# A change to a kernel

A Trainium2 kernel in raw Bass. Each change is traced through the code before it is run; then its result is given, and at the end why.

## The inputs

From the reference program:

~~~python
D_MODEL = 1024
BATCH = 1
SEQ = 256
DEPTH = 2
CHUNK = 64
RMS_EPS = 1e-6
CONV_WIDTH = D_MODEL // 2
SHORT_CONV_K = 3
SB_HEADS = 8
SB_HEAD_DIM = 64
SB_WIDTH = SB_HEADS * SB_HEAD_DIM
Q_BLOCK = 128
EVEN_PROJ = 3 * CONV_WIDTH + 3 * SB_WIDTH
EVEN_MIX = CONV_WIDTH + SB_WIDTH
D_INNER = 2 * D_MODEL
SSM_HEAD_DIM = 64
SSM_HEADS = D_INNER // SSM_HEAD_DIM
SSM_GROUPS = 8
SSM_HPG = SSM_HEADS // SSM_GROUPS
SSM_STATE = 128
SSM_CONV_K = 4
SSM_CONV_DIM = D_INNER + 2 * SSM_GROUPS * SSM_STATE
ODD_PROJ = D_INNER + SSM_CONV_DIM + SSM_HEADS
N_EXPERT_GROUPS = 4
EXPERTS_PER_GROUP = 8
N_EXPERTS = N_EXPERT_GROUPS * EXPERTS_PER_GROUP
TOP_K_EXPERT = 2
EXPERT_FF = 512
MOE_BLOCK = 256
kernel_name = 'hybrid_conv_stickbreak_ssd_hmoe'
~~~

The reference program's inputs, by name, type and shape:

~~~text
x: float32 [1, 256, 1024]
even_w_in: float32 [1, 1024, 3072]
even_conv_w: float32 [1, 3, 512]
even_w_out: float32 [1, 1024, 1024]
odd_in_proj: float32 [1, 1024, 6176]
odd_conv_w: float32 [1, 4, 4096]
odd_conv_b: float32 [1, 4096]
odd_dt_bias: float32 [1, 32]
odd_a_log: float32 [1, 32]
odd_d_skip: float32 [1, 32]
odd_norm_w: float32 [1, 2048]
odd_out_proj: float32 [1, 2048, 1024]
norm_mix: float32 [2, 1024]
norm_ffn: float32 [2, 1024]
router_g_w: float32 [2, 1024, 4]
router_g_b: float32 [2, 4]
router_e_w: float32 [2, 4, 1024, 8]
router_e_b: float32 [2, 4, 8]
expert_w_gate: float32 [2, 32, 1024, 512]
expert_w_up: float32 [2, 32, 1024, 512]
expert_w_down: float32 [2, 32, 512, 1024]
final_norm: float32 [1024]
~~~

## The kernel

This version passes the check below. Parts that the changes do not touch are left out, as marked.

~~~python
from contextlib import ExitStack, contextmanager
import concourse.bass as bass
from concourse import mybir
F32 = mybir.dt.float32
BF16 = mybir.dt.bfloat16
I32 = mybir.dt.int32
ALU = mybir.AluOpType
ACT = mybir.ActivationFunctionType
AX = mybir.AxisListType.X
P = 128
D = 1024
KC = D // P
TT = 2
SEQ = TT * P
EVEN_UNITS = 4
ODD_UNITS = 8
HPG = 4
HD = 64
HEADS = 32
XB0, BB0, CB0 = 2048, 4096, 5120
DT0 = 6144
NE = 32
NG = 4
EPG = 8
FF = 512
CAP = 32
MAXB = SEQ // CAP
EPS = 1e-6
BIG = 1.0e30
ds = bass.ds
class Chain:
    def __init__(self, eng, sem, base=0):
        self.eng, self.sem, self.base, self.n = eng, sem, base, 0
    def link(self, ins):
        ins.then_inc(self.sem, 1)
        self.n += 1
        self.eng.wait_ge(self.sem, self.base + self.n)
    @contextmanager
    def loop(self, start, end, per):
        first = self.base + self.n
        with self.eng.Fori(start, end) as i:
            self.base, self.n = (i - start) * per + first, 0
            yield i
            assert self.n == per, (self.n, per)
        self.base, self.n = first + (end - start) * per, 0
SEMS = """
# ... lines 47 to 57 left out
z1_done z1_exp z1_silu x1_done x1_tap x1_conv x1_exp x1_silu bc_done bc_tap bc_conv bc_exp bc_silu
gsel_done csrow_done seg_done decay_done cb_done decay_used xst_done xdt_done y_done yz_done yss_done yms_done yguess mix1_done
logits route_d route_e mask_done ranks table_done pos_t pg_done
prep_sel b_done g4_done gath_done xs_done gu_done gexp h_done ht_done ht_copied dn_done y_copied comb_done
ov_sel ov_b ov_x ov_gu ov_exp ov_h ov_ht ov_htc ov_dn ov_yc ov_done
""".split()
def trunk_program(nc, x, even_w_in, even_conv_w, even_w_out, odd_in_proj, odd_conv_w, odd_conv_b,
# ... lines 65 to 67 left out
    with ExitStack() as ctx:
        def sb(name, shape, dt=F32):
            return ctx.enter_context(nc.sbuf_tensor(name, shape, dt))
        def ps(name, shape):
            return ctx.enter_context(nc.psum_tensor(name, shape, F32))
        S = {n: ctx.enter_context(nc.semaphore(n)) for n in SEMS}
        h = sb("h", [P, TT, D])
        hs = sb("hs", [P, TT, KC, P])
        hnT = sb("hnT", [P, KC, SEQ])
        w_gu = [sb(f"w_gu{s}", [P, 2, KC, FF]) for s in range(2)]
        w_dn = [sb(f"w_dn{s}", [P, FF // P, D]) for s in range(2)]
        w_c = [sb(f"w_c{j}", [P, KC, 2, P]) for j in range(3)]
        w_o = sb("w_o", [P, 2, D])
        ident = sb("ident", [P, P])
# ... lines 82 to 86 left out
        iota = sb("iota", [P, NE])
        slot_id = sb("slot_id", [P, 1])
        descend = sb("descend", [P, NE])
        one_c = sb("one_c", [P, 1])
# ... lines 91 to 93 left out
        nffn = sb("nffn", [P, 2, KC])
# ... lines 95 to 106 left out
        table = sb("table", [1, 2 * (NE + 1)], I32)
        ARENA = 11400
        arena = sb("arena", [P, ARENA])
        def carve():
            at = [0]
            def take(*shape, rows=P):
                n = 1
                for k in shape:
                    n *= k
                v = arena[0:rows, at[0]:at[0] + n]
                at[0] += n
                assert at[0] <= ARENA, at[0]
                if len(shape) == 2:
                    v = v.rearrange("p (a b) -> p a b", a=shape[0])
                if len(shape) == 3:
                    v = v.rearrange("p (a b c) -> p a b c", a=shape[0], b=shape[1])
                return v
            return take
        take = carve()
# ... lines 126 to 132 left out
        take = carve()
        mix1 = [take(2, SEQ) for _ in range(2)]
        ez = take(2, SEQ)
# ... lines 136 to 138 left out
        cv, ecv = take(2, SEQ), take(2, SEQ)
# ... lines 140 to 146 left out
        dtv, dta, csn = (take(TT, HEADS) for _ in range(3))
        w0, dtw = take(HEADS), take(HEADS)
        take = carve()
        pos = take(TT, NE + 1)
        gates = take(TT, NE)
        mask = take(TT, NE)
        lg = take(TT, NG + NE)
# ... lines 154 to 156 left out
        cnt = take(2 * NE + 8)
        PG = take(2 * SEQ, rows=NE)
        sel = take(P, rows=NE)
        Ssel = [take(TT, CAP) for _ in range(2)]
        G4 = [take(SEQ) for _ in range(2)]
        xs = [take(KC, CAP) for _ in range(2)]
        eg, hb, hT = take(P), take(P), take(P)
        ysb = [take(256) for _ in range(2)]
        o_sel = take(P, rows=NE)
        o_S, o_G4, o_xs = take(TT, CAP), take(SEQ), take(KC, CAP)
# ... lines 167 to 172 left out
        pa, pb, wa, wb = (ps(n, [P, 512]) for n in ("pa", "pb", "wa", "wb"))
        BANKS = [pa, pb, wa, wb]
        pa2, pb2 = (b[:, :].rearrange("p (a b) -> p a b", a=2) for b in (pa, pb))
        B_ps = pa
        XG = pb[:, 0:256].rearrange("p (k s) -> p k s", k=KC)
        Y_ps = wb[:, 256:512]
        GU = [wa[:, 256 * s:256 * s + 256].rearrange("p (g n) -> p g n", g=2) for s in range(2)]
        HT_ps = wb[:, 0:P]
        w_in_e = even_w_in[0].rearrange("(p k) (b m) -> p k b m", k=KC, b=6)
# ... lines 182 to 186 left out
        block = ctx.enter_context(nc.Block())
        @block.sync
        def _(sp_):
            def chunks_even(u):
                if u:
                    sp_.wait_ge(S["gc_hid"], u)
                sp_.dma_start(w_c[0][:, :, :, :], w_in_e[:, :, 1:3, P * u:P * u + P]).then_inc(S["c0_in"], 16)
                if u:
                    sp_.wait_ge(S["gb_q"], u)
                sp_.dma_start(w_c[1][:, :, :, :], w_in_e[:, :, 0:4:3, P * u:P * u + P]).then_inc(S["c1_in"], 16)
                if u:
                    sp_.wait_ge(S["k_v"], u)
                sp_.dma_start(w_c[2][:, :, :, :], w_in_e[:, :, 4:6, P * u:P * u + P]).then_inc(S["c2_in"], 16)
            def rows_even(u):
                if u:
                    sp_.wait_ge(S["oproj"], u)
                a = w_out_e[P * u:P * u + P]
                sp_.dma_start(w_o[:, :, :], a).then_inc(S["wo_in"], 16)
            def chunks_odd(g, first=False):
                sp_.wait_ge(S["gc_hid"], EVEN_UNITS) if first else sp_.wait_ge(S["z1_done"], g)
                sp_.dma_start(w_c[0][:, :, :, :].rearrange("p k a b -> p k (a b)"),
                              w_in_o[:, :, ds(g * 256, 256)]).then_inc(S["c0_in"], 16)
                sp_.wait_ge(S["gb_q"], EVEN_UNITS) if first else sp_.wait_ge(S["x1_done"], g)
                sp_.dma_start(w_c[1][:, :, :, :].rearrange("p k a b -> p k (a b)"),
                              w_in_o[:, :, ds(g * 256 + XB0, 256)]).then_inc(S["c1_in"], 16)
                sp_.wait_ge(S["k_v"], EVEN_UNITS) if first else sp_.wait_ge(S["bc_done"], g)
                bc = w_in_o[:, :, BB0:DT0].rearrange("p k (a n) -> p k a n", a=2)
                sp_.dma_start(w_c[2][:, :, :, :], bc[:, :, :, ds(g * P, P)]).then_inc(S["c2_in"], 16)
            def rows_odd(g):
                sp_.wait_ge(S["oproj"], g + EVEN_UNITS)
                sp_.dma_start(w_o[:, :, :], w_out_o[:, ds(g * 2, 2), :]).then_inc(S["wo_in"], 16)
            def expert(l, e, s, free=True):
                if free:
                    sp_.wait_ge(S["dn_done"], e + (NE * l - 1))
                    n = sp_.value_load(table[0:1, ds(e + ((NE + 1) * l - 1), 1)], min_val=0, max_val=2 * NE)
                    sp_.wait_ge(S["ov_done"], n + 1)
                g, u, d = (w[l, ds(e, 1), :, :] for w in (expert_w_gate, expert_w_up, expert_w_down))
                gu, dn = (S["gu_in0"], S["gu_in1"])[s], (S["dn_in0"], S["dn_in1"])[s]
                sp_.dma_start(w_gu[s][:, 0], g.rearrange("a (p k) f -> p (a k) f", k=KC)).then_inc(gu, 16)
                sp_.dma_start(w_gu[s][:, 1], u.rearrange("a (p k) f -> p (a k) f", k=KC)).then_inc(gu, 16)
                sp_.dma_start(w_dn[s][:, :, :], d.rearrange("a (j p) n -> p (a j) n", p=P)).then_inc(dn, 16)
            def expert_first(l, s):
                if l:
                    sp_.wait_ge(S["dn_done"], NE * l - 1 + s)
                    n = sp_.value_load(table[0:1, (NE + 1) * l - 2 + s:(NE + 1) * l - 1 + s], min_val=0, max_val=2 * NE)
                    sp_.wait_ge(S["ov_done"], n + 1)
                expert(l, s, s, free=False)
            chunks_even(0)
            rows_even(0)
            chunks_even(1)
            for s in range(2):
                expert_first(0, s)
            for u in range(1, EVEN_UNITS):
                rows_even(u)
                if u + 1 < EVEN_UNITS:
                    chunks_even(u + 1)
            chunks_odd(0, first=True)
            rows_odd(0)
            sp_.wait_ge(S["table_done"], 1)
            with sp_.Fori(1, NE // 2) as i:
                for s in range(2):
                    expert(0, i * 2 + s, s)
            for s in range(2):
                expert_first(1, s)
            with sp_.Fori(1, ODD_UNITS) as g:
                chunks_odd(g)
                rows_odd(g)
            sp_.wait_ge(S["table_done"], 2)
            with sp_.Fori(1, NE // 2) as i:
                for s in range(2):
                    expert(1, i * 2 + s, s)
            sp_.wait_ge(S["h_next"], 5)
            sp_.dma_start(out_d, y_out).then_inc(S["out_stored"], 16)
            sp_.wait_ge(S["out_stored"], 16)
# ... lines 261 to 290 left out
        def _(act):
            chain = Chain(act, S["act_chain"])
            def af(*a, **k):
                return nc.scalar.activation(*a, **k)
# ... lines 295 to 315 left out
            def norm(n, wcol):
                if n == 0:
                    act.wait_ge(S["x_in"], 16)
                else:
                    act.wait_ge(S["h_next"], n)
                for t in range(TT):
                    ins = af(junk[:, :], h[:, t, :], ACT.Square, accum_out=st[:, 0, t:t + 1])
                    if t == 0:
                        chain.link(ins)
                ins.then_inc(S["sum_sq"], 1)
                act.wait_ge(S["mean_sq"], n + 1)
                chain.link(af(st[:, 2, :], st[:, 1, :], ACT.Ln))
                af(st[:, 3, :], st[:, 2, :], ACT.Exp, scale=-0.5).then_inc(S["rstd_guess"], 1)
                if wcol is None:
                    return
                act.wait_ge(S["hs_dve"], 2 * n + 1)
                af(hs[:, 1, :, :], h[:, 1, :].rearrange("p (q k) -> p k q", k=KC), ACT.Identity,
                   scale=st[:, 4, 1:2]).then_inc(S["hs_act"], 1)
                for b in (2, 3):
                    act.wait_ge(S["hs_t"], 4 * n + b + 1)
                    for j in range(2):
                        k = 2 * b + j
                        af(hnT[:, k, :], BANKS[b][:, 256 * j:256 * j + 256], ACT.Identity,
                           scale=wcol[:, k:k + 1]).then_inc(S["hnt_act"], 1)
# ... lines 340 to 393 left out
            def overflow(k, s):
                act.wait_ge(S["ov_gu"], k + 1)
                af(o_eg, GU[s][:, 0, :], ACT.Exp, scale=-1.0).then_inc(S["ov_exp"], 1)
                act.wait_ge(S["ov_ht"], k + 1)
                af(o_hT, HT_ps, ACT.Copy).then_inc(S["ov_htc"], 1)
                act.wait_ge(S["ov_dn"], k + 1)
                af(o_y, Y_ps, ACT.Copy).then_inc(S["ov_yc"], 1)
            def moe(l):
                if l == 0:
                    act.wait_ge(S["par_wr"], 15 * 16)
                norm(2 * l + 1, nffn[:, l, :])
                act.wait_ge(S["route_d"], l + 1)
                if l:
                    act.dma_start(fnorm, final_norm.partition_broadcast(P)).then_inc(S["fnorm_in"], 16)
                af(ee[:, :, 0:5], dd[:, :, 0:5], ACT.Exp).then_inc(S["route_e"], 1)
                act.wait_ge(S["pos_t"], l + 1)
                af(PG, wa[0:NE, :], ACT.Copy).then_inc(S["pg_done"], 1)
                act.wait_ge(S["table_done"], l + 1)
                with act.Fori(0, NE // 2) as i:
                    for s in range(2):
                        e = i * 2 + s
                        expert_block(e + NE * l, s)
                        k0 = act.value_load(table[0:1, ds(e + (NE + 1) * l, 1)], min_val=0, max_val=2 * NE)
                        k1 = act.value_load(table[0:1, ds(e + ((NE + 1) * l + 1), 1)], min_val=0, max_val=2 * NE)
                        with act.If(k0 < k1):
                            with act.Fori(k0, k1) as k:
                                overflow(k, s)
            moe(0)
            def odd_z(g):
                act.wait_ge(S["z1_done"], g + 1)
                af(ez, pa2, ACT.Exp, scale=-1.0).then_inc(S["z1_exp"], 1)
            def first_tap(src, tiles):
                for j, tile in enumerate(tiles):
                    ins = af(cv[:, j, :], src[:, j, :], ACT.Identity, scale=conv_cols[:, ds(tile + 3 * 32, 1)],
                             bias=vec_cols[:, ds(tile, 1)])
                return ins
            def odd_x(g):
                act.wait_ge(S["x1_done"], g + 1)
                if not isinstance(g, int) or g:
                    act.wait_ge(S["bc_silu"], g)
                first_tap(pb2, [g * 2, g * 2 + 1]).then_inc(S["x1_tap"], 1)
                act.wait_ge(S["x1_conv"], g + 1)
                af(ecv, cv, ACT.Exp, scale=-1.0).then_inc(S["x1_exp"], 1)
            def odd_bc(g):
                act.wait_ge(S["bc_done"], g + 1)
                act.wait_ge(S["x1_silu"], g + 1)
                first_tap(pa2, [g + 16, g + 24]).then_inc(S["bc_tap"], 1)
                act.wait_ge(S["bc_conv"], g + 1)
                af(ecv, cv, ACT.Exp, scale=-1.0).then_inc(S["bc_exp"], 1)
            def odd_decay(g):
                act.wait_ge(S["seg_done"], g + 1)
                af(decay[:, 0:2, :, :], decay[:, 0:2, :, :], ACT.Exp)
                af(decay[:, 2, :, :], wb[:, :].rearrange("p (r l) -> p r l", r=HPG), ACT.Exp
                   ).then_inc(S["decay_done"], 1)
            def odd_rstd(g):
                act.wait_ge(S["yms_done"], g + 1)
                chain.link(af(rg, ms, ACT.Ln))
                af(rg, rg, ACT.Exp, scale=-0.5).then_inc(S["yguess"], 1)
# ... lines 452 to 464 left out
            def odd_unit(g, more):
                odd_decay(g)
                if more:
                    odd_z(g + 1)
                    odd_x(g + 1)
                odd_rstd(g)
                if more:
                    odd_bc(g + 1)
            with chain.loop(0, ODD_UNITS - 1, 1) as g:
                odd_unit(g, True)
            odd_unit(ODD_UNITS - 1, False)
            moe(1)
            norm(4, None)
        @block.vector
        def _(dve):
# ... lines 480 to 486 left out
            def norm(n, wcol):
                dve.wait_ge(S["sum_sq"], n + 1)
                v.tensor_scalar(st[:, 1, :], st[:, 0, :], 1.0 / D, EPS, ALU.mult, ALU.add).then_inc(S["mean_sq"], 1)
                dve.wait_ge(S["rstd_guess"], n + 1)
                newton(st[:, 3, :], st[:, 1, :], st[:, 5, :])
                v.tensor_tensor(st[:, 4, :], st[:, 3, :], st[:, 5, :], ALU.mult).then_inc(S["hs_dve"], 1)
                dve.wait_ge(S["hs_dve"], 2 * n + 1)
                if wcol is None:
                    return
                v.tensor_scalar(hs[:, 0, :, :], h[:, 0, :].rearrange("p (q k) -> p k q", k=KC),
                                st[:, 4, 0:1], None, ALU.mult).then_inc(S["hs_dve"], 1)
                for b in (0, 1):
                    dve.wait_ge(S["hs_t"], 4 * n + b + 1)
                    v.tensor_tensor(hnT[:, 2 * b:2 * b + 2, :], BANKS[b][:, :].rearrange("p (a b) -> p a b", a=2),
                                    wcol[:, 2 * b:2 * b + 2].unsqueeze(2).to_broadcast([P, 2, SEQ]),
                                    ALU.mult).then_inc(S["hnt_dve"], 1)
# ... lines 503 to 525 left out
                def tap(k):
                    return vec_cols[:, 48 + 4 * k + u:49 + 4 * k + u]
# ... lines 528 to 534 left out
            def diag(a):
                return a.rearrange("p h (b l) -> p h b l", l=P)
# ... lines 537 to 579 left out
            def bc(a, n):
                return a.unsqueeze(2).to_broadcast([P, TT, n])
            def route(l):
# ... lines 583 to 624 left out
                                     cnt[0:1, 2 * NE:2 * NE + 1], ALU.mult, ALU.add).then_inc(S["table_done"], 1)
                link(v.memset(G4[1], 0.0))
                v.memset(ysb[1], 0.0).then_inc(S["y_copied"], 1)
            def prep_select(e, l, s):
                if isinstance(e, int) and e == 0:
                    link(v.tensor_scalar(sel, ident[0:NE, 0:1].to_broadcast([NE, P]), 1.0, None, ALU.mult))
                else:
                    link(v.tensor_scalar(sel, ident[0:NE, ds(e, 1)].to_broadcast([NE, P]), 1.0, None, ALU.mult))
                v.tensor_tensor(Ssel[s], iota[:, :].unsqueeze(1).to_broadcast([P, TT, CAP]),
                                pos[:, :, ds(e, 1)].to_broadcast([P, TT, CAP]), ALU.is_equal
                                ).then_inc(S["prep_sel"], 1)
            def prep_gates(e, l, s, combine=True):
                dve.wait_ge(S["b_done"], e + (NE + 1) * l + 1)
                if combine:
                    dve.wait_ge(S["comb_done"], e + (NE + 1) * l)
                link(v.tensor_scalar(G4[s], B_ps[:, 0:SEQ], slot_id[:, :], None, ALU.is_equal))
                v.tensor_tensor(G4[s], G4[s], B_ps[:, SEQ:], ALU.mult).then_inc(S["g4_done"], 1)
                dve.wait_ge(S["gath_done"], e + (NE + 1) * l + 1)
                v.tensor_tensor(xs[s], XG, nffn[:, l, :].unsqueeze(2).to_broadcast([P, KC, CAP]), ALU.mult
                                ).then_inc(S["xs_done"], 1)
            def overflow(e, k, l, s):
                oc = Chain(dve, S["ovf_chain"], k * 8)
                dve.wait_ge(S["ov_done"], k + 1)
                oc.link(v.tensor_scalar(o_sel, ident[0:NE, ds(e, 1)].to_broadcast([NE, P]), 1.0, None, ALU.mult))
                v.tensor_tensor(o_S, o_iota.unsqueeze(1).to_broadcast([P, TT, CAP]),
                                pos[:, :, ds(e, 1)].to_broadcast([P, TT, CAP]), ALU.is_equal).then_inc(S["ov_sel"], 1)
                dve.wait_ge(S["ov_b"], k + 1)
                oc.link(v.tensor_scalar(o_G4, B_ps[:, 0:SEQ], o_slot, None, ALU.is_equal))
                oc.link(v.tensor_tensor(o_G4, o_G4, B_ps[:, SEQ:], ALU.mult))
                v.tensor_tensor(o_xs, XG, nffn[:, l, :].unsqueeze(2).to_broadcast([P, KC, CAP]), ALU.mult
                                ).then_inc(S["ov_x"], 1)
                oc.link(v.tensor_scalar(o_iota, o_iota, float(CAP), None, ALU.add))
                oc.link(v.tensor_scalar(o_slot, o_slot, float(CAP), None, ALU.add))
                dve.wait_ge(S["ov_exp"], k + 1)
                oc.link(v.tensor_scalar(o_eg, o_eg, 1.0, None, ALU.add))
                oc.link(v.reciprocal(o_eg, o_eg))
                oc.link(v.tensor_tensor(o_eg, o_eg, GU[s][:, 0, :], ALU.mult))
                v.tensor_tensor(o_h, o_eg, GU[s][:, 1, :], ALU.mult).then_inc(S["ov_h"], 1)
                assert oc.n == 8
            def moe(l):
                if l == 0:
                    dve.wait_ge(S["par_wr"], 15 * 16)
                norm(2 * l + 1, nffn[:, l, :])
                route(l)
                dve.wait_ge(S["pg_done"], l + 1)
                prep_select(0, l, 0)
                prep_gates(0, l, 0, combine=False)
                with chain.loop(0, NE // 2, 2 * 7) as i:
                    for s in range(2):
                        e = i * 2 + s
                        E = e + NE * l
                        prep_select(e + 1, l, 1 - s)
                        dve.wait_ge(S["gexp"], E + 1)
                        link(v.tensor_scalar(eg, eg, 1.0, None, ALU.add))
                        link(v.reciprocal(eg, eg))
                        link(v.tensor_tensor(eg, eg, GU[s][:, 0, :], ALU.mult))
                        v.tensor_tensor(hb, eg, GU[s][:, 1, :], ALU.mult).then_inc(S["h_done"], 1)
                        k0 = dve.value_load(table[0:1, ds(e + (NE + 1) * l, 1)], min_val=0, max_val=2 * NE)
                        k1 = dve.value_load(table[0:1, ds(e + ((NE + 1) * l + 1), 1)], min_val=0, max_val=2 * NE)
                        link(v.tensor_scalar(o_iota, iota[:, :], float(CAP), None, ALU.add))
                        link(v.tensor_scalar(o_slot, slot_id[:, :], float(CAP), None, ALU.add))
                        prep_gates(e + 1, l, 1 - s)
                        with dve.If(k0 < k1):
                            with dve.Fori(k0, k1) as k:
                                overflow(e, k, l, s)
                dve.wait_ge(S["comb_done"], (NE + 1) * (l + 1))
                for c in range(4):
                    a = h[:, :, 256 * c:256 * c + 256]
                    ins = v.tensor_tensor(a, a, acc[:, c, :].rearrange("p (t n) -> p t n", t=TT), ALU.add)
                    if c < 3:
                        link(ins)
                ins.then_inc(S["h_next"], 1)
            moe(0)
            norm(2, nmix[:, 1, :])
            def odd_z(g, p):
                dve.wait_ge(S["z1_exp"], g + 1)
                link(v.tensor_scalar(ez, ez, 1.0, None, ALU.add))
                link(v.reciprocal(ez, ez))
                v.tensor_tensor(sz[p], ez, pa2, ALU.mult).then_inc(S["z1_silu"], 1)
            def taps(src, tiles):
                for m in (1, 2, 3):
                    for j, tile in enumerate(tiles):
                        w = conv_cols[:, ds(tile + (3 - m) * 32, 1)]
                        ins = v.scalar_tensor_tensor(cv[:, j, m:], src[:, j, 0:SEQ - m], w, cv[:, j, m:],
                                                     ALU.mult, ALU.add)
                    if m < 3:
                        link(ins)
                return ins
            def odd_x(g, p):
                dve.wait_ge(S["x1_tap"], g + 1)
                taps(pb2, [g * 2, g * 2 + 1]).then_inc(S["x1_conv"], 1)
                dve.wait_ge(S["x1_exp"], g + 1)
                link(v.tensor_scalar(ecv, ecv, 1.0, None, ALU.add))
                link(v.reciprocal(ecv, ecv))
                v.tensor_tensor(xT[p], cv, ecv, ALU.mult).then_inc(S["x1_silu"], 1)
            def odd_bc(g, p):
                dve.wait_ge(S["bc_tap"], g + 1)
                taps(pa2, [g + 16, g + 24]).then_inc(S["bc_conv"], 1)
                dve.wait_ge(S["bc_exp"], g + 1)
                link(v.tensor_scalar(ecv, ecv, 1.0, None, ALU.add))
                link(v.reciprocal(ecv, ecv))
                v.tensor_tensor(bcT[p], cv, ecv, ALU.mult).then_inc(S["bc_silu"], 1)
            def group_selector(g):
                v.tensor_scalar(gsel, group_of[:, ds(g, 1)].to_broadcast([HEADS, P]), 1.0, None, ALU.mult).then_inc(S["gsel_done"], 1)
# ... lines 729 to 802 left out
                if more:
                    group_selector(g + 1)
                    odd_bc(g + 1, 1 - p)
            with chain.loop(0, (ODD_UNITS - 2) // 2, 2 * 17) as i:
                for p in range(2):
                    odd_unit(i * 2 + p, p, True)
            odd_unit(ODD_UNITS - 2, 0, True)
# ... lines 810 to 821 left out
        def _(pe):
# ... lines 823 to 925 left out
            def route(l):
                transposes(2 * l + 1)
                if l == 0:
                    pe.wait_ge(S["par_wr"], 15 * 16)
                for t in range(TT):
                    for k in range(KC):
                        ins = mm(pa[:, 64 * t:64 * t + NG + NE], hnT[:, k, P * t:P * t + P], wr[:, l, k, :],
                                 start=(k == 0), stop=(k == KC - 1))
                ins.then_inc(S["logits"], 1)
                pe.wait_ge(S["h_next"], 2 * l + 1)
                zero_acc()
                pe.wait_ge(S["mask_done"], 2 * l + 1)
                mm(pb[:, 0:NE], upper[:, :], mask[:, 0, :], start=True, stop=True)
                mm(pb[:, NE:2 * NE], upper[:, :], mask[:, 1, :], start=True, stop=False)
                mm(pb[:, NE:2 * NE], ones[:, :], mask[:, 0, :], start=False, stop=True)
                mm(pb[:, 2 * NE:3 * NE], ones[:, :], mask[:, 0, :], start=True, stop=False)
                mm(pb[:, 2 * NE:3 * NE], ones[:, :], mask[:, 1, :], start=False, stop=True).then_inc(S["ranks"], 1)
                pe.wait_ge(S["mask_done"], 2 * l + 2)
                for t in range(TT):
                    nc.tensor.transpose(wa[0:NE, P * t:P * t + P], pos[:, t, 0:NE], ident[:, :])
                    ins = nc.tensor.transpose(wa[0:NE, SEQ + P * t:SEQ + P * t + P], gates[:, t, :], ident[:, :])
                ins.then_inc(S["pos_t"], 1)
            def gather(selector, slots, done_b=None):
                ins = mm(B_ps[:, :], selector, PG, start=True, stop=True)
                if done_b is not None:
                    ins.then_inc(done_b, 1)
                for k in range(KC):
                    for t in range(TT):
                        ins = mm(XG[:, k, :], hs[:, t, k, :], slots[:, t, :], start=(t == 0), stop=(t == TT - 1))
                return ins
            def prep(e, l, s):
                pe.wait_ge(S["prep_sel"], e + (NE + 1) * l + 1)
                if l or not (isinstance(e, int) and e == 0):
                    pe.wait_ge(S["g4_done"], e + (NE + 1) * l)
                    pe.wait_ge(S["xs_done"], e + (NE + 1) * l)
                gather(sel, Ssel[s], S["b_done"]).then_inc(S["gath_done"], 1)
            def gate_up(xb, s):
                for k in range(KC):
                    for j in range(4):
                        ins = mm(GU[s][32 * j:32 * j + 32, :, :], xb[:, k, :], w_gu[s][:, :, k, P * j:P * j + P],
                                 start=(k == 0), stop=(k == KC - 1))
                return ins
            def down(ht, s):
                for j in range(4):
                    for c in range(4):
                        ins = mm(Y_ps[32 * c:32 * c + 32, :], ht[:, 32 * j:32 * j + 32],
                                 w_dn[s][:, j, 256 * c:256 * c + 256], start=(j == 0), stop=(j == 3))
                return ins
# ... lines 974 to 980 left out
            def overflow(k, E, l, s):
                pe.wait_ge(S["ov_sel"], k + 1)
                pe.wait_ge(S["y_copied"], E + (l + 2))
                gather(o_sel, o_S).then_inc(S["ov_b"], 1)
                pe.wait_ge(S["ov_x"], k + 1)
                gate_up(o_xs, s).then_inc(S["ov_gu"], 1)
                pe.wait_ge(S["ov_h"], k + 1)
                nc.tensor.transpose(HT_ps, o_h, ident[:, :]).then_inc(S["ov_ht"], 1)
                pe.wait_ge(S["ov_htc"], k + 1)
                down(o_hT, s).then_inc(S["ov_dn"], 1)
                pe.wait_ge(S["ov_yc"], k + 1)
                combine(o_G4, o_y).then_inc(S["ov_done"], 1)
            def moe(l):
                route(l)
                pe.wait_ge(S["pg_done"], l + 1)
                pe.wait_ge(S["table_done"], l + 1)
                prep(0, l, 0)
                with pe.Fori(0, NE // 2) as i:
                    for s in range(2):
                        e = i * 2 + s
                        E = e + NE * l
                        pe.wait_ge((S["gu_in0"], S["gu_in1"])[s], i * 32 + (NE // 2 * l + 1) * 32)
                        pe.wait_ge(S["xs_done"], e + (NE + 1) * l + 1)
                        gate_up(xs[s], s).then_inc(S["gu_done"], 1)
                        prep(e + 1, l, 1 - s)
                        pe.wait_ge(S["y_copied"], E + (l + 1))
                        pe.wait_ge(S["h_done"], E + 1)
                        nc.tensor.transpose(HT_ps, hb, ident[:, :]).then_inc(S["ht_done"], 1)
                        combine(G4[1 - s], ysb[1 - s]).then_inc(S["comb_done"], 1)
                        pe.wait_ge((S["dn_in0"], S["dn_in1"])[s], i * 16 + (NE // 2 * l + 1) * 16)
                        pe.wait_ge(S["ht_copied"], E + 1)
                        down(hT, s).then_inc(S["dn_done"], 1)
                        k0 = pe.value_load(table[0:1, ds(e + (NE + 1) * l, 1)], min_val=0, max_val=2 * NE)
                        k1 = pe.value_load(table[0:1, ds(e + ((NE + 1) * l + 1), 1)], min_val=0, max_val=2 * NE)
                        with pe.If(k0 < k1):
                            with pe.Fori(k0, k1) as k:
                                overflow(k, E, l, s)
                pe.wait_ge(S["y_copied"], (NE + 1) * (l + 1))
                combine(G4[1], ysb[1]).then_inc(S["comb_done"], 1)
# ... lines 1020 to 1052 left out
            def odd_c(g):
                project(pa[:, SEQ:], w_c[2], 1).then_inc(S["bc_done"], 1)
# ... lines 1055 to 1096 left out
            def odd_unit(g, p, more):
                odd_rows(g)
                if more:
                    odd_c0(g + 1)
                odd_scores(g, p)
                if more:
                    odd_c1(g + 1)
                odd_y(g)
                if more:
                    odd_b(g + 1)
                odd_ss(g)
                if more:
                    odd_c(g + 1)
                odd_out(g, p)
# ... lines 1111 to 1116 left out
_INS = ['x', 'even_w_in', 'even_conv_w', 'even_w_out', 'odd_in_proj', 'odd_conv_w', 'odd_conv_b',
# ... lines 1118 to 1120 left out
def kernel(**inputs):
# ... lines 1122 to 1127 left out
    for name in _INS:
        a = _np.ascontiguousarray(inputs[name])
        arrays[f"in_{name}"] = a
        args.append(nc.dram_tensor(f"in_{name}", a.shape, _mybir.dt.from_np(a.dtype), kind="ExternalInput").ap())
    args.append(nc.dram_tensor("out_0", (1, SEQ, D), _mybir.dt.from_np(_np.dtype("float32")),
# ... lines 1133 to 1137 left out
~~~

## The check

Each version is built for the chip and then run in the instruction-level simulator with its race detector on. The run must end, and the outputs must be finite and agree with the reference within bounds. A version can fail by a data race, a semaphore race, a deadlock, NaN or inf, wrong values, a read of memory that it has not written, or a refusal by the build. The simulator fills memory that was never written with NaN and refuses most reads of bytes that still belong to an earlier tile.

## Change 1, to the kernel above

~~~diff
--- before.py
+++ after.py
@@ -23,6 +23,7 @@
 NG = 4
 EPG = 8
 FF = 512
+QUAD = 4
 CAP = 32
 MAXB = SEQ // CAP
 EPS = 1e-6
@@ -58,7 +59,7 @@
 z1_done z1_exp z1_silu x1_done x1_tap x1_conv x1_exp x1_silu bc_done bc_tap bc_conv bc_exp bc_silu
 gsel_done csrow_done seg_done decay_done cb_done decay_used xst_done xdt_done y_done yz_done yss_done yms_done yguess mix1_done
 logits route_d route_e mask_done ranks table_done pos_t pg_done
-prep_sel b_done g4_done gath_done xs_done gu_done gexp h_done ht_done ht_copied dn_done y_copied comb_done
+prep_sel quad_sel b_done g4_done gath_done xs_done gu_done gexp h_done ht_done ht_copied dn_done y_copied comb_done
 ov_sel ov_b ov_x ov_gu ov_exp ov_h ov_ht ov_htc ov_dn ov_yc ov_done
 """.split()
 def trunk_program(nc, x, even_w_in, even_conv_w, even_w_out, odd_in_proj, odd_conv_w, odd_conv_b,
@@ -147,7 +148,7 @@
         dtv, dta, csn = (take(TT, HEADS) for _ in range(3))
         w0, dtw = take(HEADS), take(HEADS)
         take = carve()
-        pos = take(TT, NE + 1)
+        pos = take(TT, NE + QUAD)
         gates = take(TT, NE)
         mask = take(TT, NE)
         lg = take(TT, NG + NE)
@@ -157,9 +158,9 @@
         cnt = take(2 * NE + 8)
         PG = take(2 * SEQ, rows=NE)
         sel = take(P, rows=NE)
-        Ssel = [take(TT, CAP) for _ in range(2)]
+        quad_slots = take(TT, QUAD * CAP)
         G4 = [take(SEQ) for _ in range(2)]
-        xs = [take(KC, CAP) for _ in range(2)]
+        xs = take(KC, QUAD * CAP)
         eg, hb, hT = take(P), take(P), take(P)
         ysb = [take(256) for _ in range(2)]
         o_sel = take(P, rows=NE)
@@ -174,7 +175,8 @@
         BANKS = [pa, pb, wa, wb]
         pa2, pb2 = (b[:, :].rearrange("p (a b) -> p a b", a=2) for b in (pa, pb))
         B_ps = pa
-        XG = pb[:, 0:256].rearrange("p (k s) -> p k s", k=KC)
+        XG = pb[:, :].rearrange("p (k s) -> p k s", k=KC // 2)
+        o_XG = pb[:, 0:256].rearrange("p (k s) -> p k s", k=KC)
         Y_ps = wb[:, 256:512]
         GU = [wa[:, 256 * s:256 * s + 256].rearrange("p (g n) -> p g n", g=2) for s in range(2)]
         HT_ps = wb[:, 0:P]
@@ -187,16 +189,12 @@
         block = ctx.enter_context(nc.Block())
         @block.sync
         def _(sp_):
-            def chunks_even(u):
+            def chunk_even(u, c):
+                blocks = (slice(1, 3), slice(0, 4, 3), slice(4, 6))[c]
                 if u:
-                    sp_.wait_ge(S["gc_hid"], u)
-                sp_.dma_start(w_c[0][:, :, :, :], w_in_e[:, :, 1:3, P * u:P * u + P]).then_inc(S["c0_in"], 16)
-                if u:
-                    sp_.wait_ge(S["gb_q"], u)
-                sp_.dma_start(w_c[1][:, :, :, :], w_in_e[:, :, 0:4:3, P * u:P * u + P]).then_inc(S["c1_in"], 16)
-                if u:
-                    sp_.wait_ge(S["k_v"], u)
-                sp_.dma_start(w_c[2][:, :, :, :], w_in_e[:, :, 4:6, P * u:P * u + P]).then_inc(S["c2_in"], 16)
+                    sp_.wait_ge((S["gc_hid"], S["gb_q"], S["k_v"])[c], u)
+                sp_.dma_start(w_c[c][:, :, :, :], w_in_e[:, :, blocks, P * u:P * u + P]
+                              ).then_inc((S["c0_in"], S["c1_in"], S["c2_in"])[c], 16)
             def rows_even(u):
                 if u:
                     sp_.wait_ge(S["oproj"], u)
@@ -215,46 +213,51 @@
             def rows_odd(g):
                 sp_.wait_ge(S["oproj"], g + EVEN_UNITS)
                 sp_.dma_start(w_o[:, :, :], w_out_o[:, ds(g * 2, 2), :]).then_inc(S["wo_in"], 16)
-            def expert(l, e, s, free=True):
-                if free:
-                    sp_.wait_ge(S["dn_done"], e + (NE * l - 1))
-                    n = sp_.value_load(table[0:1, ds(e + ((NE + 1) * l - 1), 1)], min_val=0, max_val=2 * NE)
-                    sp_.wait_ge(S["ov_done"], n + 1)
-                g, u, d = (w[l, ds(e, 1), :, :] for w in (expert_w_gate, expert_w_up, expert_w_down))
+            def slot_free(l, e):
+                sp_.wait_ge(S["dn_done"], e + (NE * l - 1))
+                n = sp_.value_load(table[0:1, ds(e + ((NE + 1) * l - 1), 1)], min_val=0, max_val=2 * NE)
+                sp_.wait_ge(S["ov_done"], n + 1)
+            def expert_part(l, e, s, part):
                 gu, dn = (S["gu_in0"], S["gu_in1"])[s], (S["dn_in0"], S["dn_in1"])[s]
-                sp_.dma_start(w_gu[s][:, 0], g.rearrange("a (p k) f -> p (a k) f", k=KC)).then_inc(gu, 16)
-                sp_.dma_start(w_gu[s][:, 1], u.rearrange("a (p k) f -> p (a k) f", k=KC)).then_inc(gu, 16)
-                sp_.dma_start(w_dn[s][:, :, :], d.rearrange("a (j p) n -> p (a j) n", p=P)).then_inc(dn, 16)
-            def expert_first(l, s):
-                if l:
-                    sp_.wait_ge(S["dn_done"], NE * l - 1 + s)
-                    n = sp_.value_load(table[0:1, (NE + 1) * l - 2 + s:(NE + 1) * l - 1 + s], min_val=0, max_val=2 * NE)
-                    sp_.wait_ge(S["ov_done"], n + 1)
-                expert(l, s, s, free=False)
-            chunks_even(0)
+                w = (expert_w_gate, expert_w_up, expert_w_down)[part][l, ds(e, 1), :, :]
+                if part < 2:
+                    sp_.dma_start(w_gu[s][:, part], w.rearrange("a (p k) f -> p (a k) f", k=KC)).then_inc(gu, 16)
+                else:
+                    sp_.dma_start(w_dn[s][:, :, :], w.rearrange("a (j p) n -> p (a j) n", p=P)).then_inc(dn, 16)
+            def expert_stream(l):
+                with sp_.Fori(1, NE // 2) as i:
+                    for s in range(2):
+                        slot_free(l, i * 2 + s)
+                        for part in range(3):
+                            expert_part(l, i * 2 + s, s, part)
+            for c in range(3):
+                chunk_even(0, c)
             rows_even(0)
-            chunks_even(1)
-            for s in range(2):
-                expert_first(0, s)
-            for u in range(1, EVEN_UNITS):
-                rows_even(u)
-                if u + 1 < EVEN_UNITS:
-                    chunks_even(u + 1)
+            for c in range(3):
+                chunk_even(1, c)
+            for u in range(2, EVEN_UNITS):
+                for c in range(3):
+                    expert_part(0, u - 2, u - 2, c)
+                    chunk_even(u, c)
+                rows_even(u - 1)
+            rows_even(EVEN_UNITS - 1)
             chunks_odd(0, first=True)
             rows_odd(0)
             sp_.wait_ge(S["table_done"], 1)
-            with sp_.Fori(1, NE // 2) as i:
-                for s in range(2):
-                    expert(0, i * 2 + s, s)
+            expert_stream(0)
             for s in range(2):
-                expert_first(1, s)
-            with sp_.Fori(1, ODD_UNITS) as g:
-                chunks_odd(g)
+                sp_.wait_ge(S["dn_done"], NE - 1 + s)
+                n = sp_.value_load(table[0:1, NE - 1 + s:NE + s], min_val=0, max_val=2 * NE)
+                sp_.wait_ge(S["ov_done"], n + 1)
+                for part in range(3):
+                    expert_part(1, s, s, part)
+            chunks_odd(1)
+            with sp_.Fori(1, ODD_UNITS - 1) as g:
+                chunks_odd(g + 1)
                 rows_odd(g)
+            rows_odd(ODD_UNITS - 1)
             sp_.wait_ge(S["table_done"], 2)
-            with sp_.Fori(1, NE // 2) as i:
-                for s in range(2):
-                    expert(1, i * 2 + s, s)
+            expert_stream(1)
             sp_.wait_ge(S["h_next"], 5)
             sp_.dma_start(out_d, y_out).then_inc(S["out_stored"], 16)
             sp_.wait_ge(S["out_stored"], 16)
@@ -419,9 +422,13 @@
                             with act.Fori(k0, k1) as k:
                                 overflow(k, s)
             moe(0)
+            def sigmoid(e):
+                chain.link(af(e, e, ACT.Ln, bias=one_c[:, :]))
+                return af(e, e, ACT.Exp, scale=-1.0)
             def odd_z(g):
                 act.wait_ge(S["z1_done"], g + 1)
-                af(ez, pa2, ACT.Exp, scale=-1.0).then_inc(S["z1_exp"], 1)
+                chain.link(af(ez, pa2, ACT.Exp, scale=-1.0))
+                sigmoid(ez).then_inc(S["z1_exp"], 1)
             def first_tap(src, tiles):
                 for j, tile in enumerate(tiles):
                     ins = af(cv[:, j, :], src[:, j, :], ACT.Identity, scale=conv_cols[:, ds(tile + 3 * 32, 1)],
@@ -433,13 +440,15 @@
                     act.wait_ge(S["bc_silu"], g)
                 first_tap(pb2, [g * 2, g * 2 + 1]).then_inc(S["x1_tap"], 1)
                 act.wait_ge(S["x1_conv"], g + 1)
-                af(ecv, cv, ACT.Exp, scale=-1.0).then_inc(S["x1_exp"], 1)
+                chain.link(af(ecv, cv, ACT.Exp, scale=-1.0))
+                sigmoid(ecv).then_inc(S["x1_exp"], 1)
             def odd_bc(g):
                 act.wait_ge(S["bc_done"], g + 1)
                 act.wait_ge(S["x1_silu"], g + 1)
                 first_tap(pa2, [g + 16, g + 24]).then_inc(S["bc_tap"], 1)
                 act.wait_ge(S["bc_conv"], g + 1)
-                af(ecv, cv, ACT.Exp, scale=-1.0).then_inc(S["bc_exp"], 1)
+                chain.link(af(ecv, cv, ACT.Exp, scale=-1.0))
+                sigmoid(ecv).then_inc(S["bc_exp"], 1)
             def odd_decay(g):
                 act.wait_ge(S["seg_done"], g + 1)
                 af(decay[:, 0:2, :, :], decay[:, 0:2, :, :], ACT.Exp)
@@ -470,7 +479,7 @@
                 odd_rstd(g)
                 if more:
                     odd_bc(g + 1)
-            with chain.loop(0, ODD_UNITS - 1, 1) as g:
+            with chain.loop(0, ODD_UNITS - 1, 7) as g:
                 odd_unit(g, True)
             odd_unit(ODD_UNITS - 1, False)
             moe(1)
@@ -625,23 +634,25 @@
                                      cnt[0:1, 2 * NE:2 * NE + 1], ALU.mult, ALU.add).then_inc(S["table_done"], 1)
                 link(v.memset(G4[1], 0.0))
                 v.memset(ysb[1], 0.0).then_inc(S["y_copied"], 1)
-            def prep_select(e, l, s):
-                if isinstance(e, int) and e == 0:
-                    link(v.tensor_scalar(sel, ident[0:NE, 0:1].to_broadcast([NE, P]), 1.0, None, ALU.mult))
-                else:
-                    link(v.tensor_scalar(sel, ident[0:NE, ds(e, 1)].to_broadcast([NE, P]), 1.0, None, ALU.mult))
-                v.tensor_tensor(Ssel[s], iota[:, :].unsqueeze(1).to_broadcast([P, TT, CAP]),
-                                pos[:, :, ds(e, 1)].to_broadcast([P, TT, CAP]), ALU.is_equal
+            def select_row(e):
+                v.tensor_scalar(sel, ident[0:NE, ds(e, 1)].to_broadcast([NE, P]), 1.0, None, ALU.mult
                                 ).then_inc(S["prep_sel"], 1)
-            def prep_gates(e, l, s, combine=True):
+            def select_quad(q):
+                v.tensor_tensor(quad_slots.rearrange("p t (e s) -> p t e s", e=QUAD),
+                                iota[:, :].unsqueeze(1).unsqueeze(1).to_broadcast([P, TT, QUAD, CAP]),
+                                pos[:, :, ds(q * QUAD, QUAD)].unsqueeze(3).to_broadcast([P, TT, QUAD, CAP]),
+                                ALU.is_equal).then_inc(S["quad_sel"], 1)
+            def gathered(q, l, half):
+                dve.wait_ge(S["gath_done"], q * 2 + (2 * (NE // QUAD + 1) * l + half + 1))
+                k = slice(KC // 2 * half, KC // 2 * half + KC // 2)
+                v.tensor_tensor(xs[:, k, :], XG, nffn[:, l, k].unsqueeze(2).to_broadcast([P, KC // 2, QUAD * CAP]),
+                                ALU.mult).then_inc(S["xs_done"], 1)
+            def slot_gates(e, l, s, combine=True):
                 dve.wait_ge(S["b_done"], e + (NE + 1) * l + 1)
                 if combine:
                     dve.wait_ge(S["comb_done"], e + (NE + 1) * l)
                 link(v.tensor_scalar(G4[s], B_ps[:, 0:SEQ], slot_id[:, :], None, ALU.is_equal))
                 v.tensor_tensor(G4[s], G4[s], B_ps[:, SEQ:], ALU.mult).then_inc(S["g4_done"], 1)
-                dve.wait_ge(S["gath_done"], e + (NE + 1) * l + 1)
-                v.tensor_tensor(xs[s], XG, nffn[:, l, :].unsqueeze(2).to_broadcast([P, KC, CAP]), ALU.mult
-                                ).then_inc(S["xs_done"], 1)
             def overflow(e, k, l, s):
                 oc = Chain(dve, S["ovf_chain"], k * 8)
                 dve.wait_ge(S["ov_done"], k + 1)
@@ -651,7 +662,7 @@
                 dve.wait_ge(S["ov_b"], k + 1)
                 oc.link(v.tensor_scalar(o_G4, B_ps[:, 0:SEQ], o_slot, None, ALU.is_equal))
                 oc.link(v.tensor_tensor(o_G4, o_G4, B_ps[:, SEQ:], ALU.mult))
-                v.tensor_tensor(o_xs, XG, nffn[:, l, :].unsqueeze(2).to_broadcast([P, KC, CAP]), ALU.mult
+                v.tensor_tensor(o_xs, o_XG, nffn[:, l, :].unsqueeze(2).to_broadcast([P, KC, CAP]), ALU.mult
                                 ).then_inc(S["ov_x"], 1)
                 oc.link(v.tensor_scalar(o_iota, o_iota, float(CAP), None, ALU.add))
                 oc.link(v.tensor_scalar(o_slot, o_slot, float(CAP), None, ALU.add))
@@ -667,13 +678,19 @@
                 norm(2 * l + 1, nffn[:, l, :])
                 route(l)
                 dve.wait_ge(S["pg_done"], l + 1)
-                prep_select(0, l, 0)
-                prep_gates(0, l, 0, combine=False)
-                with chain.loop(0, NE // 2, 2 * 7) as i:
-                    for s in range(2):
-                        e = i * 2 + s
+                select_row(0)
+                select_quad(0)
+                slot_gates(0, l, 0, combine=False)
+                gathered(0, l, 0)
+                gathered(0, l, 1)
+                with chain.loop(0, NE // QUAD, QUAD * 6) as q:
+                    for j in range(QUAD):
+                        s = j % 2
+                        e = q * QUAD + j
                         E = e + NE * l
-                        prep_select(e + 1, l, 1 - s)
+                        select_row(e + 1)
+                        if j == 1:
+                            select_quad(q + 1)
                         dve.wait_ge(S["gexp"], E + 1)
                         link(v.tensor_scalar(eg, eg, 1.0, None, ALU.add))
                         link(v.reciprocal(eg, eg))
@@ -683,7 +700,10 @@
                         k1 = dve.value_load(table[0:1, ds(e + ((NE + 1) * l + 1), 1)], min_val=0, max_val=2 * NE)
                         link(v.tensor_scalar(o_iota, iota[:, :], float(CAP), None, ALU.add))
                         link(v.tensor_scalar(o_slot, slot_id[:, :], float(CAP), None, ALU.add))
-                        prep_gates(e + 1, l, 1 - s)
+                        slot_gates(e + 1, l, 1 - s)
+                        if j == QUAD - 1:
+                            gathered(q + 1, l, 0)
+                            gathered(q + 1, l, 1)
                         with dve.If(k0 < k1):
                             with dve.Fori(k0, k1) as k:
                                 overflow(e, k, l, s)
@@ -698,8 +718,6 @@
             norm(2, nmix[:, 1, :])
             def odd_z(g, p):
                 dve.wait_ge(S["z1_exp"], g + 1)
-                link(v.tensor_scalar(ez, ez, 1.0, None, ALU.add))
-                link(v.reciprocal(ez, ez))
                 v.tensor_tensor(sz[p], ez, pa2, ALU.mult).then_inc(S["z1_silu"], 1)
             def taps(src, tiles):
                 for m in (1, 2, 3):
@@ -714,15 +732,11 @@
                 dve.wait_ge(S["x1_tap"], g + 1)
                 taps(pb2, [g * 2, g * 2 + 1]).then_inc(S["x1_conv"], 1)
                 dve.wait_ge(S["x1_exp"], g + 1)
-                link(v.tensor_scalar(ecv, ecv, 1.0, None, ALU.add))
-                link(v.reciprocal(ecv, ecv))
                 v.tensor_tensor(xT[p], cv, ecv, ALU.mult).then_inc(S["x1_silu"], 1)
             def odd_bc(g, p):
                 dve.wait_ge(S["bc_tap"], g + 1)
                 taps(pa2, [g + 16, g + 24]).then_inc(S["bc_conv"], 1)
                 dve.wait_ge(S["bc_exp"], g + 1)
-                link(v.tensor_scalar(ecv, ecv, 1.0, None, ALU.add))
-                link(v.reciprocal(ecv, ecv))
                 v.tensor_tensor(bcT[p], cv, ecv, ALU.mult).then_inc(S["bc_silu"], 1)
             def group_selector(g):
                 v.tensor_scalar(gsel, group_of[:, ds(g, 1)].to_broadcast([HEADS, P]), 1.0, None, ALU.mult).then_inc(S["gsel_done"], 1)
@@ -803,7 +817,7 @@
                 if more:
                     group_selector(g + 1)
                     odd_bc(g + 1, 1 - p)
-            with chain.loop(0, (ODD_UNITS - 2) // 2, 2 * 17) as i:
+            with chain.loop(0, (ODD_UNITS - 2) // 2, 2 * 11) as i:
                 for p in range(2):
                     odd_unit(i * 2 + p, p, True)
             odd_unit(ODD_UNITS - 2, 0, True)
@@ -945,24 +959,24 @@
                     nc.tensor.transpose(wa[0:NE, P * t:P * t + P], pos[:, t, 0:NE], ident[:, :])
                     ins = nc.tensor.transpose(wa[0:NE, SEQ + P * t:SEQ + P * t + P], gates[:, t, :], ident[:, :])
                 ins.then_inc(S["pos_t"], 1)
-            def gather(selector, slots, done_b=None):
-                ins = mm(B_ps[:, :], selector, PG, start=True, stop=True)
-                if done_b is not None:
-                    ins.then_inc(done_b, 1)
-                for k in range(KC):
+            def rows_of(e, l):
+                pe.wait_ge(S["prep_sel"], e + (NE + 1) * l + 1)
+                if l or not isinstance(e, int):
+                    pe.wait_ge(S["g4_done"], e + (NE + 1) * l)
+                mm(B_ps[:, :], sel, PG, start=True, stop=True).then_inc(S["b_done"], 1)
+            def gather_quad(q, l, half):
+                pe.wait_ge(S["quad_sel"], q + ((NE // QUAD + 1) * l + 1))
+                if l or half or not isinstance(q, int):
+                    pe.wait_ge(S["xs_done"], q * 2 + (2 * (NE // QUAD + 1) * l + half))
+                for k in range(KC // 2):
                     for t in range(TT):
-                        ins = mm(XG[:, k, :], hs[:, t, k, :], slots[:, t, :], start=(t == 0), stop=(t == TT - 1))
-                return ins
-            def prep(e, l, s):
-                pe.wait_ge(S["prep_sel"], e + (NE + 1) * l + 1)
-                if l or not (isinstance(e, int) and e == 0):
-                    pe.wait_ge(S["g4_done"], e + (NE + 1) * l)
-                    pe.wait_ge(S["xs_done"], e + (NE + 1) * l)
-                gather(sel, Ssel[s], S["b_done"]).then_inc(S["gath_done"], 1)
-            def gate_up(xb, s):
+                        ins = mm(XG[:, k, :], hs[:, t, KC // 2 * half + k, :], quad_slots[:, t, :],
+                                 start=(t == 0), stop=(t == TT - 1))
+                ins.then_inc(S["gath_done"], 1)
+            def gate_up(xb, c0, s):
                 for k in range(KC):
                     for j in range(4):
-                        ins = mm(GU[s][32 * j:32 * j + 32, :, :], xb[:, k, :], w_gu[s][:, :, k, P * j:P * j + P],
+                        ins = mm(GU[s][32 * j:32 * j + 32, :, :], xb[:, k, c0:c0 + CAP], w_gu[s][:, :, k, P * j:P * j + P],
                                  start=(k == 0), stop=(k == KC - 1))
                 return ins
             def down(ht, s):
@@ -981,9 +995,13 @@
             def overflow(k, E, l, s):
                 pe.wait_ge(S["ov_sel"], k + 1)
                 pe.wait_ge(S["y_copied"], E + (l + 2))
-                gather(o_sel, o_S).then_inc(S["ov_b"], 1)
+                mm(B_ps[:, :], o_sel, PG, start=True, stop=True)
+                for k in range(KC):
+                    for t in range(TT):
+                        ins = mm(o_XG[:, k, :], hs[:, t, k, :], o_S[:, t, :], start=(t == 0), stop=(t == TT - 1))
+                ins.then_inc(S["ov_b"], 1)
                 pe.wait_ge(S["ov_x"], k + 1)
-                gate_up(o_xs, s).then_inc(S["ov_gu"], 1)
+                gate_up(o_xs, 0, s).then_inc(S["ov_gu"], 1)
                 pe.wait_ge(S["ov_h"], k + 1)
                 nc.tensor.transpose(HT_ps, o_h, ident[:, :]).then_inc(S["ov_ht"], 1)
                 pe.wait_ge(S["ov_htc"], k + 1)
@@ -994,15 +1012,22 @@
                 route(l)
                 pe.wait_ge(S["pg_done"], l + 1)
                 pe.wait_ge(S["table_done"], l + 1)
-                prep(0, l, 0)
-                with pe.Fori(0, NE // 2) as i:
-                    for s in range(2):
-                        e = i * 2 + s
+                rows_of(0, l)
+                gather_quad(0, l, 0)
+                gather_quad(0, l, 1)
+                with pe.Fori(0, NE // QUAD) as q:
+                    for j in range(QUAD):
+                        s = j % 2
+                        i = q * (QUAD // 2) + j // 2
+                        e = q * QUAD + j
                         E = e + NE * l
                         pe.wait_ge((S["gu_in0"], S["gu_in1"])[s], i * 32 + (NE // 2 * l + 1) * 32)
-                        pe.wait_ge(S["xs_done"], e + (NE + 1) * l + 1)
-                        gate_up(xs[s], s).then_inc(S["gu_done"], 1)
-                        prep(e + 1, l, 1 - s)
+                        if j == 0:
+                            pe.wait_ge(S["xs_done"], q * 2 + (2 * (NE // QUAD + 1) * l + 2))
+                        gate_up(xs, CAP * j, s).then_inc(S["gu_done"], 1)
+                        rows_of(e + 1, l)
+                        if j == QUAD - 1:
+                            gather_quad(q + 1, l, 0)
                         pe.wait_ge(S["y_copied"], E + (l + 1))
                         pe.wait_ge(S["h_done"], E + 1)
                         nc.tensor.transpose(HT_ps, hb, ident[:, :]).then_inc(S["ht_done"], 1)
@@ -1010,6 +1035,8 @@
                         pe.wait_ge((S["dn_in0"], S["dn_in1"])[s], i * 16 + (NE // 2 * l + 1) * 16)
                         pe.wait_ge(S["ht_copied"], E + 1)
                         down(hT, s).then_inc(S["dn_done"], 1)
+                        if j == QUAD - 1:
+                            gather_quad(q + 1, l, 1)
                         k0 = pe.value_load(table[0:1, ds(e + (NE + 1) * l, 1)], min_val=0, max_val=2 * NE)
                         k1 = pe.value_load(table[0:1, ds(e + ((NE + 1) * l + 1), 1)], min_val=0, max_val=2 * NE)
                         with pe.If(k0 < k1):
~~~

### Trace

**Step 1. Hunks in order.**
- Constants: `QUAD = 4`; new semaphore `quad_sel`.
- Arena: `pos` widens to 36 columns per tile; `quad_slots` replaces two `Ssel`; one `xs` of (8, 128) replaces two of (8, 32).
- PSUM: `XG` becomes all of `pb`, viewed (4, 128); `o_XG` keeps the old view.
- SP: `chunk_even` per chunk; expert 0 and 1 loads interleaved; `rows_even` and `rows_odd` issued one chunk set later; `expert_stream`.
- ACT: `sigmoid` by Ln and Exp; chain 1 to 7 per odd unit.
- DVE: `select_row`, `select_quad`, `gathered`, `slot_gates`; moe chain 4 × 6; odd chain 2 × 11.
- PE: `rows_of`, `gather_quad` in two halves; `gate_up` takes a column offset; the loop runs over quads.

**Step 2. Space and shapes.** `pos` grows by 6 floats, the slots by 128 and `xs` by 512: 646 in all. The printed moe takes sum to 4376 floats against 11400; lines 154-156 and 167-172 are left out, so the total cannot be formed. `XG` is 4 × 128 = 512 fp32, exactly one 2 KiB bank. `select_quad` uses three free dimensions: iota strides (0, 0, 1), pos (36, 1, 0). The Trainium skill names the tensor-tensor layout as three 3-D patterns, with partitions carried separately, so it fits. `iota` has 32 columns, equal to CAP.

**Step 3. Are all 36 columns of `pos` written?** At q = 7, j = 1, `select_quad(8)` reads columns 32 to 35, inside the width. `route` is partly left out, so who writes 33 to 35 is not shown. These are arena floats 32-35 and 68-71. The first phase's carve also starts at offset 0, but its lines are left out. What do the values affect? Only quad 8, gathered into `xs` after the last `gate_up` of the layer; the next layer overwrites `xs` from quad 0 before reading it. `is_equal` yields 0 or 1 from any stale finite value. Results are safe; a never-written read stays a residual risk that printed lines neither prove nor exclude.

**Step 4. Counts per layer.** `quad_sel`: 1 + 8 = 9, and PE waits `q + 9l + 1`. `gath_done` and `xs_done`: 2 + 16 = 18, matching `2 * (NE // QUAD + 1) * l`. `prep_sel`, `b_done`, `g4_done` and `comb_done`: 33 each.
At l = 0, `gather_quad(0, 0, 0)` has no `xs_done` wait; half 1 waits for 1. At q = 3 the prefetch of quad 4 waits `xs_done` 8, then 9; quads 0 to 3 give exactly 8. At l = 1, quad 0 waits 18 and then 19. Row 0 of layer 1 waits `g4_done` 33. All agree.

**Step 5. Is the single `xs` overwritten while in use?** `gathered(q + 1, l, 0)` writes after `gath_done` from a gather that PE issues after `gate_up` of j = 3. The skill says matmuls start and complete in program order, so those `gate_up` reads are over. At the next j = 0 PE waits for `2(q + 1) + 2` in `xs_done`, both halves. Later j need no new wait because nothing rewrites `xs`.

**Step 6. `quad_slots`, `sel` and bank `pb`.** `select_quad(q + 1)` at j = 1 follows `gathered(q, l, 1)`, whose `gath_done` wait covers the last PE reader. `select_row(e + 1)` follows `slot_gates(e)`, which waited for `b_done`. Half 0 enters `pb` only after both prior halves were read; half 1 waits for half 0's reader. Each k group finishes its two matmuls before the next `start`, so clearing the bank's bits drops no partial sum.

**Step 7. Does overflow collide with the prefetched quad?** At j = 3 PE issues half 1 before the `If`. DVE runs both `gathered` calls before its `If`, then sends `ov_sel`. PE's overflow waits `ov_sel` before writing `o_XG`; DVE is strict FIFO and drains its pipe between operations, and the `oc.link` wait intervenes as well. At j < 3 no quad data is pending in `pb`. The old `o_XG` is read before `ov_x`, which PE awaits. No collision remains.

**Step 8. Is there a cycle at j = 3?** PE: gate_up, row e+1, half 0 (prerequisites already met), transpose on `h_done`, combine, down, half 1. DVE: h, `slot_gates` (needs `b_done` and this combine's `comb_done`), half 0, half 1. PE's half 1 needs DVE's half 0, which needs only the combine already issued. ACT's `expert_block` is left out, but it feeds `ht_copied` and `y_copied` under unchanged counts. The order advances.

**Step 9. Chains.** DVE moe: three for `eg`, two for `o_iota` and `o_slot`, one in `slot_gates` = 6. Odd DVE: six links removed from 17 = 11. ACT odd: one in rstd plus two in each of z, x, bc = 7. The assertions in `loop` hold.

**Step 10. Does dropping the DVE links expose `cv`?** The last tap increments `x1_conv`; ACT waits for it and later increments `x1_exp`; DVE waits for that before `cv * ecv`. The tap is thereby ordered ahead. The same holds for bc. On ACT, Exp, Ln, Exp in place are each linked except the last, which carries the published increment. `one_c` is an existing [P, 1] tensor whose writer is left out. The maths is exp(−ln(1 + e^−z)) = 1/(1 + e^−z).

**Step 11. SP even order.** `chunk_even(2, c)` waits counts of 2, i.e. unit 1's projections, and now precedes `rows_even(1)`. Unit 1's projections need chunk 1 and at most unit 0's output, whose rows were issued earlier. `rows_even(1)` precedes the u = 3 waits, so unit 2 can proceed. The PE even order is left out, yet either projecting ahead or unit by unit works. Expert 0 gives `gu_in0` 32 and `dn_in0` 16; PE's first waits are those full counts, so shared increments cannot mislead.

**Step 12. SP odd order.** `chunks_odd(2)` waits `bc_done` 2, raised in PE `odd_unit(0)` by `odd_c(1)` before `odd_out(0)`. Then `rows_odd(1)` waits `oproj` 5. `chunks_odd(7)` waits 7, from unit 5, whose rows were issued a trip earlier. `rows_odd(7)` follows the loop. Layer 1's first slots wait `dn_done` 31 + s and `table[31 + s]`, matching the old formula. No cycle appears.

**Step 13. Forecast.** No ordering or count fault was found. The riskiest new access is the single-buffered `xs` across the quad boundary, closed by `dve.wait_ge(S["gath_done"], ...)` behind the last `gate_up`. The remaining doubt is columns 33-35 of `pos`, where the writer is unseen and the result unused. A pass is expected.

Verdict before the run: it passes the check (chance of passing: 82 in 100).

### Result

The version deadlocked.

~~~text
DeadlockException: Deadlock detected!
simulate(): machine quiescent with 44 timeline(s) still parked — deadlock:
  core 0 I-2726: parked on SemWait { wait: SyncWait { sync_type: semaphore, id: 217, ant_name: Some("ov_exp"), wait_mode: sem_ge_reg, wait_value: None, wait_reg: Some("DVE_tmp_2695") }, receive_overhead_ns: 7 }
  core 0 I-5136: parked on SemWait { wait: SyncWait { sync_type: semaphore, id: 215, ant_name: Some("ov_x"), wait_mode: sem_ge_imm, wait_value: Some(8), wait_reg: None }, receive_overhead_ns: 29 }
  core 0 I-5629: parked on SemWait { wait: SyncWait { sync_type: semaphore, id: 96, ant_name: Some("barrier_Pool_Activation_PE_DVE_SP_gather"), wait_mode: sem_ge_imm, wait_value: Some(4), wait_reg: None }, receive_overhead_ns: 8 }
[cut]
~~~

## Trying a fix

The message parks one wait on `ov_exp` at a register value, DVE's `dve.wait_ge(S["ov_exp"], k + 1)`, and another, I-5136, on `ov_x` at the immediate 8. The latter is PE's wait in `overflow`, where `k` should be the loop register. Change 1 inlined the gather there, and its `for k in range(KC):` rebinds the parameter `k`, leaving 7 after the eight projections; so `k + 1` is 8. DVE raises `ov_x` once per overflow block. On the first block it reaches 1 and DVE waits for `ov_exp`; ACT needs `ov_gu` first, which PE raises only past its wait. The other lines are cut. PE's waits on `ov_h`, `ov_htc` and `ov_yc` carry the same 8. A repair must keep `k` intact; renaming the inner loop variable mends all four. `gather_quad` and `gate_up` have no block index `k` to lose.

~~~diff
--- before.py
+++ after.py
@@ -997,7 +997,7 @@
                 pe.wait_ge(S["y_copied"], E + (l + 2))
                 mm(B_ps[:, :], o_sel, PG, start=True, stop=True)
-                for k in range(KC):
+                for kc in range(KC):
                     for t in range(TT):
-                        ins = mm(o_XG[:, k, :], hs[:, t, k, :], o_S[:, t, :], start=(t == 0), stop=(t == TT - 1))
+                        ins = mm(o_XG[:, kc, :], hs[:, t, kc, :], o_S[:, t, :], start=(t == 0), stop=(t == TT - 1))
                 ins.then_inc(S["ov_b"], 1)
                 pe.wait_ge(S["ov_x"], k + 1)
~~~

With `kc` inside, every PE wait in `overflow` again asks for the current block's count, and DVE, ACT and PE alternate as before the change. The patch alters no count, operand or space. What the deadlock hid is what follows it in layer 1: the rest of the expert loop with its quad counts, and the final norm. Columns 33 to 35 of `pos` also remain a doubt. The counts recomputed from the printed lines agree, so a pass is likely. Chance of passing: 82 in 100.

The patched version passed the check.

The check passed with four PE waits rebuilt, so the patch cures the deadlock and gives up nothing of the change; no chip ran the patched version. The check also accepts the read of `pos` columns 33 to 35, without showing who writes them. Corrections: the "eight projections" are sixteen gather matmuls over eight values of `k`. "every PE wait in `overflow`" is too wide: `y_copied` asks for `E + (l + 2)`, and `ov_sel` never lost `k`. "alters no count" is false of those four waits, whose 8 becomes `k + 1`. "The other lines are cut" is not exact: a third parked wait, I-5629 on a barrier semaphore, is printed as well.

## Why change 1 failed

The deciding rule is Python's scoping: a `for` target rebinds a parameter of the same name in its function, and `wait_ge` is built with the value that the name holds at that line. Before the change the loop stood inside `gather`, whose `k` was local, so the waits kept the register from `pe.Fori(k0, k1)`. A chip would likely hang too (not run), since the built program holds the unmet wait.

The trace in hindsight. Step 7 went wrong. It looked only for collisions in `pb` and accepted "which PE awaits" without asking what value that wait holds. Step 1 had not listed the inlining of `gather` into `overflow`, so no step read the new loop under the signature `overflow(k, E, l, s)`. Step 13's claim of no ordering or count fault falls with it. Step 8's conclusion holds only for the path without overflow.

Two smaller slips: step 3 names floats 32-35 and 68-71, but columns 33 to 35 are floats 33-35 and 69-71. Step 7 also says without limit that DVE drains between operations, while the VectorE page of the Trainium skill says that an operation that is not held starts earlier; the order it needed, a read of `pb` before PE's write, holds all the same. The doubt about those `pos` columns did not fail the patched version, which keeps that read.

To carry over. When a helper is inlined into a function, check each name that its lines assign, loop variables included, against the parameters and local names that the function still uses, and evaluate every later use, waits included, with the value the name then holds.
